# A change to a kernel

A Trainium2 kernel in raw Bass. Each change is traced through the code before it is run; then its result is given, and at the end why.

## The inputs

From the reference program:

~~~python
D_MODEL = 1024
BATCH = 1
SEQ = 1024
DEPTH = 1
GRID_W = 64
CTX_LEN = 256
MLA_HEADS = 8
QK_NOPE = 128
QK_ROPE = 64
V_DIM = 128
Q_LORA = 384
KV_LORA = 256
ROPE_BASE = 10000.0
ROPE_PAIRS = QK_ROPE // 4
Q_BLOCK = 128
ATTN_SCALE = (QK_NOPE + QK_ROPE) ** -0.5
MLA_WIDTH = MLA_HEADS * V_DIM
ML_HEADS = 4
ML_INNER = 1024
ML_HEAD_DIM = ML_INNER // ML_HEADS
QKV_BLOCK = 4
QKV_NBLK = ML_INNER // QKV_BLOCK
CONV_W = 5
CHUNK = 128
N_EXPERTS = 16
EXPERT_FF = 1024
CAP_FACTOR = 2
EPS = 1e-6
IN_SIZES = (Q_LORA, KV_LORA, QK_ROPE, ML_INNER, ML_INNER, D_MODEL, D_MODEL)
IN_DIM = Q_LORA + KV_LORA + QK_ROPE + 2 * ML_INNER + 2 * D_MODEL
DEPTH_2 = 2
D_MIX = D_MODEL
W_F = D_MIX // 4
W_ATT = D_MIX // 4
W_CONV = D_MIX // 4
W_POOL = D_MIX // 4
HEAD_DIM = 64
N_HEADS = W_ATT // HEAD_DIM
N_KV_HEADS = N_HEADS // 2
GQA = N_HEADS // N_KV_HEADS
KV_DIM = N_KV_HEADS * HEAD_DIM
ATT_SCALE = HEAD_DIM ** -0.5
ROPE_FREQS = HEAD_DIM // 4
ROPE_THETA = 10000.0
F_HEADS = 4
def setup_inputs(seed=0):
    out = dict(first_inputs(seed))
    for name, value in second_inputs(seed + 1).items():
        if name != "x":
            out[name + "_2"] = value
    return out
def setup_inputs(seed=0):
    import zlib
    import numpy as np
    out = dict(_drawn_inputs(seed))
    spreads = {}
    factors = {'ctx': 5.923,
     'c_ctx': 4.805,
     'b_mod': 3.984,
     'norm1': 8.0,
     'q_norm': 8.0,
     'w_uq': 4.228,
     'kv_norm': 8.0,
     'conv_b': 8.0,
     'ml_norm': 8.0,
     'ml_skip': 8.0,
     'norm2': 8.0,
     'final_norm': 2.93,
     'ctx_2': 8.0,
     'c_ctx_2': 6.458,
     'b_mod_2': 2.769,
     'q_gain_2': 23.506,
     'k_gain_2': 23.594,
     'conv_b_2': 42.648,
     'pool_scale_2': 10.571}
    for name, (base, spread) in spreads.items():
        noise = np.random.default_rng([zlib.crc32(name.encode()), seed]).standard_normal(out[name].shape)
        drawn = base * np.exp(spread * noise) if base else spread * noise
        out[name] = __import__('jax').numpy.asarray(drawn.astype(out[name].dtype))
    for name, factor in factors.items():
        out[name] = (out[name] * factor).astype(out[name].dtype)
    return out
~~~

## The kernel

This version passes the check below. Parts that the changes do not touch are left out, as marked.

~~~python
from contextlib import ExitStack
import numpy as np
import concourse.bass as bass
from concourse import mybir
F32 = mybir.dt.float32
FR = mybir.dt.float32r
I32 = mybir.dt.int32
U32 = mybir.dt.uint32
ALU = mybir.AluOpType
ACT = mybir.ActivationFunctionType
AX = mybir.AxisListType
ds = bass.ds
P = 128
BANK = 512
D = 1024
KD = D // P
N_LAT, N_CTX = 1024, 256
N_ALL = N_CTX + N_LAT
LT, CT = N_LAT // P, N_CTX // P
# ... lines 20 to 23 left out
HEADS, NOPE, ROPE, VD = 8, 128, 64, 128
# ... lines 25 to 31 left out
N_EXP, FF = 16, 1024
CAP = 2 * N_LAT // N_EXP
FT = FF // P
# ... lines 35 to 39 left out
T_Q, T_K, T_V, T_ZA, T_UF, T_ZF, T_B, T_C, T_H, T_ZC, T_UP, T_ZP = 0, 2, 3, 4, 6, 8, 10, 12, 14, 16, 18, 20
# ... lines 41 to 86 left out
    def sb(self, name, shape, dt=F32):
        return self.enter_context(self.nc.sbuf_tensor(f"{self.tag}_{name}", shape, dt))
    def ps(self, name, shape, dt=F32):
        return self.enter_context(self.nc.psum_tensor(f"{self.tag}_{name}", shape, dt))
    def sem(self, name):
        self.sems.append(self.nc.alloc_semaphore(f"{self.tag}_{name}"))
        return self.sems[-1]
# ... lines 94 to 100 left out
        self.eng, self.sem, self.n, self.base = eng, sem, 0, 0
# ... lines 102 to 105 left out
def accumulate(nc, out, pairs):
    last = len(pairs) - 1
    for n, (lhsT, rhs) in enumerate(pairs):
        mm = nc.tensor.matmul(out, lhsT, rhs, start=n == 0, stop=n == last)
    return mm
# ... lines 111 to 113 left out
    return bass.AP(tensor=ap.tensor, offset=ap.offset, ap=[[0, parts]] + [list(x) for x in ap.ap])
def modulation(nc, g):
    io = g.io
    RING = 6
    MOD_N = 2 * 6 * D
    with Phase(nc, "mod") as ph:
        raw = ph.sb("raw", [P, 2, P])
# ... lines 121 to 125 left out
        tp = ph.ps("tp", [P, 2, BANK])
# ... lines 127 to 130 left out
        w_in = [ph.sem(f"w_in{j}") for j in range(RING)]
# ... lines 132 to 135 left out
        first = [(io["norm1"], 8), (io["q_norm"], 3), (io["kv_norm"], 2), (io["conv_b"], 8), (io["ml_norm"], 8),
                 (io["ml_skip"], 8), (io["conv_w"], 40)]
# ... lines 138 to 227 left out
def normed_transposed(nc, g, tag, segments, norm, mod, at_shift, at_scale, hT, low=None, scratch=None):
    with Phase(nc, tag) as ph:
# ... lines 230 to 237 left out
        SLOTS = 4
        tp = ph.ps("tp", [P, SLOTS, 2, BANK])
# ... lines 240 to 330 left out
    io = g.io
# ... lines 332 to 338 left out
        ps = ph.ps("ps", [P, 2, BANK])
        w_in, cs_in = ph.sem("w_in"), ph.sem("cs_in")
# ... lines 341 to 429 left out
    io = g.io
# ... lines 431 to 447 left out
        high, sum_ready, qp_high, qp_ready = ph.sem("high"), ph.sem("sum_ready"), ph.sem("qp_high"), ph.sem("qp_ready")
# ... lines 449 to 482 left out
                def load(head, j, first):
                    if not first:
                        b, earlier = use(head - 1, PROJ - 1)
                        sp.wait_ge(full[b], earlier + 1)
                    q_cols = io["w_uq"].rearrange("(k p) n -> p k n", p=P)
                    kv_cols = io["w_ukv"].rearrange("(k p) n -> p k n", p=P)
                    sp.dma_start(wq[:, :, 0:QK], q_cols[:, :, ds(head * QK, QK)]).then_inc(wt_in, 16)
                    sp.dma_start(wq[:, :, QK:], q_cols[:, :, ds(head * QK + NOPE, ROPE)]).then_inc(wt_in, 16)
                    sp.dma_start(wkv[:], kv_cols[:, :, ds(head * (NOPE + VD), NOPE + VD)]).then_inc(wt_in, 16)
# ... lines 492 to 553 left out
                def one(head, j, first):
                    project(head, j)
                    if first:
                        for t in range(LAG):
                            scores(head, t, j)
                    for h, t in steps(head, first):
                        scores(head, (t + LAG) % LT, j)
                        pe.wait_ge(p_ready, h * LT + t + 1)
                        turn(h, t, 0)
                        turn(h, t, 1)
                        if first and t == 0:
                            turn(h, t, 2)
                        else:
                            pj = j if h is head and t > 0 else 1 - j
                            turn(h, t, 2, output(before(h, t)[1], pj))
# ... lines 569 to 616 left out
                def one(head, j, first):
                    copy_projections(head, j)
                    if first:
                        exp(head, 0)
                    for h, t in steps(head, first):
                        exp(*after(h, t))
                        copy_turned(h, t, 0)
                        copy_turned(h, t, 1)
                        copy_turned(h, t, 2, None if first and t == 0 else before(h, t))
# ... lines 626 to 672 left out
                def one(head, j, first):
                    split(head, j)
                    if first:
                        maximum(head, 0)
                    for h, t in steps(head, first):
                        maximum(*after(h, t))
                        normalise(h, t)
# ... lines 680 to 685 left out
def credit(eng, sem, n):
    eng.sem_inc(sem, n)
def stream_weights(sp, view, w, w_in, tile_done, segs, width=P):
# ... lines 689 to 709 left out
    io = g.io
# ... lines 711 to 713 left out
        ps = ph.ps("ps", [P, 2, 2, BANK])
        w_in = [ph.sem(f"w_in{j}") for j in range(2)]
# ... lines 716 to 720 left out
                stream_weights(sp, io["w_in"].rearrange("(k p) n -> p k n", p=P), w, w_in, tile_done, segs)
# ... lines 722 to 751 left out
def inner(nc, g):
    io = g.io
    with Phase(nc, "inn") as ph:
        w = ph.sb("w", [P, 2, KD, P])
        cv = ph.sb("cv", [P, 2, W_PAD])
        ps = ph.ps("ps", [P, 2, 3, BANK])
        w_in = [ph.sem(f"w_in{j}") for j in range(2)]
# ... lines 759 to 763 left out
        with nc.Block() as block:
            @block.sync
            def _(sp):
                stream_weights(sp, io["w_in"].rearrange("(k p) n -> p k n", p=P), w, w_in, tile_done, segs)
# ... lines 768 to 802 left out
            def _(dve):
# ... lines 804 to 806 left out
                with dve.Fori(0, KD // 2) as i:
                    for j in range(2):
# ... lines 809 to 811 left out
                        for tp in range(TAPS):
                            src = g.xm[:, ds(t, 1), tp:tp + n_out].rearrange("p o n -> p (o n)")
# ... lines 814 to 821 left out
    io = g.io
# ... lines 823 to 827 left out
        ps = ph.ps("ps", [P, 2, BANK])
# ... lines 829 to 894 left out
def gate_rows(nc, g):
    io = g.io
    with Phase(nc, "gro") as ph:
# ... lines 898 to 907 left out
        tp = ph.ps("tp", [P, 2, BANK])
# ... lines 909 to 915 left out
        with nc.Block() as block:
# ... lines 917 to 962 left out
            def _(dve):
# ... lines 964 to 994 left out
                flat = colp[:].rearrange("p u q r -> p (u q r)")
# ... lines 996 to 1007 left out
def mlstm(nc, g):
    io = g.io
    with Phase(nc, "mls") as ph:
# ... lines 1011 to 1027 left out
        dn = ph.sb("dn", [P, 4, 2])
# ... lines 1029 to 1031 left out
        S, H, U = sb_, hb, ub
# ... lines 1033 to 1061 left out
        with nc.Block() as block:
# ... lines 1063 to 1158 left out
            def _(act):
                act.sem_inc(free[0], 1)
                act.sem_inc(free[1], 1)
                with act.Fori(0, ML_HEADS // 2) as i:
                    for j in range(2):
                        head = 2 * i + j
                        for n, (dst, parts) in enumerate(projections(j)):
                            if n % 2 == 0:
                                act.wait_ge(full[0], head * (PU // 2) + n // 2 + 1)
                                src = U[:, 0, 0, :] if n < 8 else U[:, 0, 0, :].rearrange("p (a n) -> p a n", a=2)
# ... lines 1169 to 1180 left out
            def _(dve):
# ... lines 1182 to 1184 left out
                with dve.Fori(0, ML_HEADS // 2) as i:
# ... lines 1186 to 1188 left out
                    for j in range(2):
                        head = 2 * i + j
                        dve.wait_ge(ld[j], 64 * (i + 1))
                        for n, (dst, parts) in enumerate(projections(j)):
                            if n % 2 == 1:
                                dve.wait_ge(full[1], head * (PU // 2) + n // 2 + 1)
                                src = U[:, 0, 1, :] if n < 8 else U[:, 0, 1, :].rearrange("p (a n) -> p a n", a=2)
                                dve.tensor_copy(dst, src).then_inc(free[1], 1)
                        for u in range(NT):
# ... lines 1198 to 1220 left out
                            if u >= CT:
# ... lines 1222 to 1232 left out
                                for d in range(2):
                                    c = tile_of(u, d) - CT
                                    dst = g.hs[:, c, ds(head * DH, DH)]
                                    first = u - CT < LT // 2
# ... lines 1237 to 1243 left out
def readout(nc, g):
    io = g.io
    with Phase(nc, "rdo") as ph:
# ... lines 1247 to 1252 left out
        tp = ph.ps("tp", [P, 4, BANK])
        ps = ph.ps("ps", [P, 2, 2, BANK])
# ... lines 1255 to 1258 left out
        w_in = [ph.sem(f"w_in{j}") for j in range(2)]
# ... lines 1260 to 1357 left out
def merge(nc, g):
    io = g.io
    with Phase(nc, "mrg") as ph:
# ... lines 1361 to 1365 left out
        h2 = ph.sb("h2", [P, 2, D])
# ... lines 1367 to 1371 left out
        tp = ph.ps("tp", [P, 2, BANK])
        lg = ph.ps("lg", [P, BANK])
        at = ph.ps("at", [P, BANK])
# ... lines 1375 to 1381 left out
        with nc.Block() as block:
# ... lines 1383 to 1396 left out
            def _(pool):
                for n in range(LT):
                    pool.wait_ge(h2_done, n + 1)
                    pool.dma_start(g.x1[n * P:(n + 1) * P, :], x[:, n % 2, :]).then_inc(stored[n % 2], 16)
                    pool.dma_start(g.h2[n * P:(n + 1) * P, :], h2[:, n % 2, :]).then_inc(stored[n % 2], 16)
# ... lines 1402 to 1404 left out
            def _(pe):
# ... lines 1406 to 1412 left out
                def route_tile(n):
# ... lines 1414 to 1422 left out
                    accumulate(nc, lg[:, 0:N_EXP], [(h2T[:, n % 2, k * P:(k + 1) * P], wr[:, k, :])
                                                    for k in range(KD)]).then_inc(logits, 1)
                def turn_aff(n):
                    pe.wait_ge(aff, n + 1)
                    pe.wait_ge(aff_c, n)
                    pe.transpose(at[0:N_EXP, 0:P], pr[:, n % 2, :], g.ident[:]).then_inc(aff_t, 1)
# ... lines 1429 to 1438 left out
            def _(act):
                def probabilities(n):
                    j = n % 2
                    act.wait_ge(nmax, n + 1)
                    act.activation(pr[:, j, :], lg[:, 0:N_EXP], ACT.Exp, bias=st[:, j, 4:5],
                                   accum_out=st[:, j, 5:6]).then_inc(exped, 1)
                for n in range(LT):
# ... lines 1446 to 1452 left out
                    for b in range(2):
                        act.wait_ge(turned, 2 * n + b + 1)
                        act.activation(h2T[:, j, b * BANK:(b + 1) * BANK], tp[:, b, :], ACT.Copy).then_inc(h2t_done, 1)
                probabilities(LT - 1)
            @block.vector
            def _(dve):
# ... lines 1459 to 1461 left out
                def softmax(n):
# ... lines 1463 to 1466 left out
                    step(dve.tensor_reduce(st[:, j, 6:7], lg[:, 0:N_EXP], AX.X, ALU.max))
# ... lines 1468 to 1471 left out
                def copy_aff(n):
                    dve.wait_ge(aff_t, n + 1)
                    dve.tensor_copy(g.affT[:, n * P:(n + 1) * P], at[0:N_EXP, 0:P]).then_inc(aff_c, 1)
                for n in range(LT):
# ... lines 1476 to 1479 left out
                    step(dve.tensor_tensor(h2[:, j, :], acc[:, j].rearrange("p c n -> p (c n)"), g1[:], ALU.mult))
                    dve.wait_ge(x_in[j], 16 * (n // 2 + 1))
                    dve.tensor_tensor(x[:, j, :], x[:, j, :], h2[:, j, :], ALU.add).then_inc(x1_done, 1)
                    dve.wait_ge(squared, n + 1)
                    dve.tensor_scalar(st[:, j, 1:2], st[:, j, 0:1], 1.0 / D, EPS, ALU.mult, ALU.add).then_inc(var_done, 1)
                    dve.wait_ge(root_done, n + 1)
                    step(dve.reciprocal(st[:, j, 3:4], st[:, j, 2:3]))
                    step(dve.scalar_tensor_tensor(h2[:, j, :], x[:, j, :], st[:, j, 3:4], a2[:], ALU.mult, ALU.mult))
                    dve.tensor_tensor(h2[:, j, :], h2[:, j, :], b2[:], ALU.add).then_inc(h2_done, 1)
                    if n:
# ... lines 1490 to 1500 stand in the diff
        val = ph.sb("val", [N_EXP, CAP])
        idx = ph.sb("idx", [N_EXP, CAP], U32)
        idf = ph.sb("idf", [N_EXP, CAP])
        zero = ph.sb("zero", [P, D])
        tp = ph.ps("tp", [P, BANK])
        dve_step, found, turned, cleared, stored = (ph.sem(n) for n in (
            "dve_step", "found", "turned", "cleared", "stored"))
# ... lines 1508 to 1515 stand in the diff
                pool.wait_ge(cleared, 1)
                for n in range(LT):
                    pool.dma_start(g.moe[n * P:(n + 1) * P, :], zero[:]).then_inc(stored, 16)
                pool.wait_ge(stored, 16 * LT)
            @block.vector
            def _(dve):
                step = Steps(dve, dve_step)
                src = g.affT
                for r in range(CAP // 8):
                    cur = g.affT[:, :] if r == 0 else work[:, (r - 1) % 2, :]
                    a = slice(8 * r, 8 * r + 8)
# ... lines 1527 to 1529 left out
                dve.tensor_copy(idf[:], idx[:]).then_inc(found, 1)
                dve.wait_ge(turned, 1)
                step(dve.tensor_copy(g.gval[:], tp[:, 0:N_EXP]))
                step(dve.tensor_copy(g.gidx[:], tp[:, N_EXP:2 * N_EXP]))
            @block.tensor
            def _(pe):
                pe.wait_ge(found, 1)
# ... lines 1537 to 1668 stand in the diff
        g2, fn = ph.sb("g2", [P, D]), ph.sb("fn", [P, D])
        x = ph.sb("x", [P, LT, D])
        y = ph.sb("y", [P, LT, D])
        junk = ph.sb("junk", [P, 2, D])
        st = ph.sb("st", [P, LT, 4])
        loaded = ph.sem("loaded")
        x_in = [ph.sem(f"x_in{n}") for n in range(LT)]
        names = ("x2_done", "squared", "var_done", "root_done", "out_done", "dve_step", "stored")
        x2_done, squared, var_done, root_done, out_done, dve_step, stored = (ph.sem(n) for n in names)
        with nc.Block() as block:
            @block.sync
            def _(sp):
                sp.dma_start(g2[:], spread(g.modrow[0, 5 * D:6 * D])).then_inc(loaded, 16)
                for n in range(LT):
                    sp.dma_start(x[:, n, :], g.x1[n * P:(n + 1) * P, :]).then_inc(x_in[n], 16)
                    sp.dma_start(y[:, n, :], g.moe[n * P:(n + 1) * P, :]).then_inc(x_in[n], 16)
# ... lines 1685 to 1718 left out
def over_tiles(eng, segs, body):
    base = 0
    for col, pairs, chunks in segs:
        for j in range(2):
            body(base + j, j, chunks, col + j * P)
        if pairs > 1:
            with eng.Fori(0, pairs - 1) as i:
# ... lines 1726 to 1729 left out
def parts_of(nc, g, l, last):
    io = g.io
    KH = KD // 2
    with Phase(nc, f"pr{l}") as ph:
        raw = ph.sb("raw", [P, 2, KH, P])
        wh, wl = ph.sb("wh", [P, 2, KH, P], FR), ph.sb("wl", [P, 2, KH, P], FR)
        ps = ph.ps("ps", [P, 2, 3, BANK])
        w_in = [ph.sem(f"w_in{h}") for h in range(2)]
        high, low, used, read_out = (ph.sem(n) for n in ("high", "low", "used", "read_out"))
        segs = [(0, 1, LAT_CHUNKS), (2 * P, 1, ALL_CHUNKS), (4 * P, 9, LAT_CHUNKS)] if last else [(0, 11, ALL_CHUNKS)]
        with nc.Block() as block:
            @block.sync
            def _(sp):
                view = io["w_in_2"][l].rearrange("(h k p) n -> h p k n", p=P, h=2)
                def load(t, j, chunks, col):
                    for h in range(2):
                        wait_count(sp, low, 2 * t + h - 1)
                        sp.dma_start(raw[:, h], view[h][:, :, ds(col, P)]).then_inc(w_in[h], 16)
                over_tiles(sp, segs, load)
            @block.tensor
            def _(pe):
                def multiply(t, j, chunks, col):
                    wait_count(pe, read_out, t - 1)
                    for h in range(2):
                        pe.wait_ge(low, 2 * t + h + 1)
                        for c, (c0, cn) in enumerate(chunks):
                            cols = slice(c0, c0 + cn)
# ... lines 1757 to 1763 left out
                        mm.then_inc(used, 1)
                over_tiles(pe, segs, multiply)
            @block.scalar
            def _(act):
                prev = []
                def read(t, j, chunks):
# ... lines 1770 to 1772 left out
                    act.activation(g.parts[:, ds(t, 1), N_CTX:].rearrange("p o n -> p (o n)"),
                                   ps[:, j, 0:2, :].rearrange("p c n -> p (c n)"), ACT.Copy).then_inc(read_out, 1)
                def step(t, j, chunks, col):
                    for h in range(2):
                        act.wait_ge(w_in[h], 16 * (t + 1))
                        wait_count(act, used, 2 * t + h - 1)
                        act.activation(wh[:, h], raw[:, h], ACT.Copy).then_inc(high, 1)
# ... lines 1780 to 1784 left out
                act.wait_ge(used, 2 * tiles)
                read(tiles - 1, 1, prev[0])
            @block.vector
            def _(dve):
                def step(t, j, chunks, col):
                    for h in range(2):
                        dve.wait_ge(high, 2 * t + h + 1)
                        dve.tensor_tensor(wl[:, h], raw[:, h], wh[:, h].bitcast(F32), ALU.subtract).then_inc(low, 1)
                over_tiles(dve, segs, step)
def queries_keys(nc, g, l, last):
    io = g.io
# ... lines 1796 to 1799 left out
        ps = ph.ps("ps", [P, 2, BANK])
# ... lines 1801 to 1853 left out
def attention_2(nc, g, l, last):
    with Phase(nc, f"at{l}") as ph:
        raw = ph.sb("raw", [P, N_ALL])
# ... lines 1857 to 1868 left out
        scored, maxed, bias_ready, exped, inv_ready, p_ready, raw_in, high, low, z_done, y_done = (
# ... lines 1870 to 1883 left out
        def half(h):
            return slice((h % 2) * HD, (h % 2) * HD + HD)
        with nc.Block() as block:
            @block.sync
            def _(sp):
                for i, (what, h) in enumerate(loads):
                    if i:
                        sp.wait_ge(low, i)
                    for side in range(2):
                        src = g.parts[h * HD:(h + 1) * HD, T_K, :] if what == "k" else \
# ... lines 1894 to 1896 left out
            def _(pe):
# ... lines 1898 to 1910 left out
                def scores(n):
# ... lines 1912 to 1916 left out
                    for c0 in range(0, keys, BANK):
                        cols = slice(c0, min(c0 + BANK, keys))
# ... lines 1919 to 1925 left out
                for n, (h, q0, keys) in enumerate(items):
# ... lines 1927 to 1930 left out
                    for c, (t0, tn) in enumerate(gs):
                        more = n - 1 if c == len(gs) - 1 and n else None
# ... lines 1933 to 2024 left out
def fourier(nc, g, l, name):
    io = g.io
# ... lines 2027 to 2029 left out
    with Phase(nc, f"f{name}{l}") as ph:
# ... lines 2031 to 2037 left out
        flat = bank[:].rearrange("p f s h n -> p (f s h) n")
# ... lines 2039 to 2109 left out
def conv_pool(nc, g, l, streams):
    io = g.io
    CP, PP = 1, 8
    with Phase(nc, f"cp{l}") as ph:
        tc = ph.sb("tc", [P, N_ALL + 3 * CP])
        yc = ph.sb("yc", [P, N_ALL])
        up = ph.sb("up", [P, N_ALL + 3 * PP])
# ... lines 2117 to 2120 left out
        ps = ph.ps("ps", [P, 2, BANK])
        zeroed, loaded, z_done, d_done, y_done, up_ready = (ph.sem(n) for n in (
# ... lines 2123 to 2130 left out
        with nc.Block() as block:
# ... lines 2132 to 2157 left out
            def _(dve):
                step = Steps(dve, dve_step)
                dve.wait_ge(loaded, 16 * (len(streams) + 4))
                for j in range(2):
                    dve.wait_ge(up_ready, j + 1)
                    src, w = up, 1
                    for q in range(2 * j + 2):
# ... lines 2165 to 2172 left out
                        src, w = dst, 2 * w
# ... lines 2174 to 2203 left out
            def _(pe):
                pe.wait_ge(loaded, 16 * (len(streams) + 4))
                for n, (j, (c0, cn)) in enumerate(jobs):
# ... lines 2207 to 2209 left out
                    accumulate(nc, ps[:, n % 2, 0:cn], [(pw[:, j, :], dd[:, j, c0:c0 + cn])]).then_inc(full, 1)
def project_out(nc, g, l, jobs):
    io = g.io
    with Phase(nc, f"po{l}") as ph:
        w = g.wo
        gate = ph.sb("gate", [P, 2, D])
# ... lines 2216 to 2221 left out
        multiplied, y_done, out_done = ph.sem("multiplied"), ph.sem("y_done"), ph.sem("out_done")
        tiles = [(src[t * P:(t + 1) * P, :], dst[t * P:(t + 1) * P, :], s, col + t * P)
                 for src, dst, s, col, n in jobs for t in range(n)]
        with nc.Block() as block:
            @block.sync
            def _(sp):
                for s in range(2):
                    a = (48 + l * 24 + 16) * P
                    sp.dma_start(gate[:, s, :], spread(g.modrow[s, a:a + D])).then_inc(loaded, 16)
                for n, (src, _, _, _) in enumerate(tiles):
                    if n >= 2:
                        sp.wait_ge(out_done, n - 1)
                    sp.dma_start(x[:, n % 2, :], src).then_inc(x_in[n % 2], 16)
# ... lines 2235 to 2242 left out
            def _(pe):
                pe.wait_ge(g.wo_in, 16)
                for n, (_, _, _, col) in enumerate(tiles):
                    if n >= 2:
                        pe.wait_ge(y_done, n - 1)
# ... lines 2248 to 2252 left out
            def _(dve):
                dve.wait_ge(loaded, 32)
                for n, (_, _, s, _) in enumerate(tiles):
# ... lines 2256 to 2259 left out
                    dve.tensor_tensor(y[:, j, :], acc[:, j].rearrange("p c n -> p (c n)"), gate[:, s, :],
                                      ALU.mult).then_inc(y_done, 1)
                    dve.wait_ge(x_in[j], 16 * (n // 2 + 1))
                    dve.wait_ge(y_done, n + 1)
                    dve.tensor_tensor(y[:, j, :], y[:, j, :], x[:, j, :], ALU.add).then_inc(out_done, 1)
def layer(nc, g, l, sb):
    last = l == 1
    x, xc = (g.xb, g.xcb) if last else (g.xa, g.io["ctx_2"])
    streams = [("lat", N_CTX, N_LAT)] if last else [("ctx", 0, N_CTX), ("lat", N_CTX, N_LAT)]
    with ExitStack() as outer:
        g.parts = sb("parts", [P, D_IN2 // P, N_ALL], outer, tag=f"l{l}")
        flat = g.parts[:].rearrange("p t n -> p (t n)")
        with ExitStack() as projecting:
            high, g.hT_low = (sb(n, [P, KD, N_ALL], projecting, dt=FR, tag=f"l{l}") for n in ("h_high", "h_low"))
# ... lines 2274 to 2283 left out
        with Phase(nc, f"wo{l}") as wo:
            g.wo, g.wo_in = flat[:, 0:KD * D].rearrange("p (k n) -> p k n", n=D), wo.sem("wo_in")
# ... lines 2286 to 2292 left out
def program(nc, io, out):
    g = Shared()
    g.io, g.out = io, out
    with ExitStack() as whole:
        def sb(name, shape, stack=whole, dt=F32, tag="g"):
            return stack.enter_context(nc.sbuf_tensor(f"{tag}_{name}", shape, dt))
        def dram(name, shape, dt=F32):
            return nc.dram_tensor("g_" + name, shape, dt).ap()
        g.ident, g.rev, g.ones, g.block64, g.rot = (sb(n, [P, P]) for n in ("ident", "rev", "ones", "block64", "rot"))
# ... lines 2302 to 2314 left out
        g.h2 = dram("h2", [N_LAT, D])
        g.moe = dram("moe", [N_LAT, D])
# ... lines 2317 to 2320 left out
        with ExitStack() as first:
            g.hT = sb("hT", [P, KD, N_ALL], first)
            normed_transposed(nc, g, "n1", [(io["ctx"], CT // 2, 1, 0), (io["x"], LT // 2, 0, N_CTX)],
                              g.pa[:, PA_NORM1:PA_NORM1 + KD], g.mod1, 0, KD, g.hT)
            with ExitStack() as att:
                g.ql = sb("ql", [P, QL, N_LAT], att)
                g.kl = sb("kl", [P, KL, N_ALL], att)
                g.kpe_hi = sb("kpe_hi", [P, N_ALL], att, FR)
                g.kpe_lo = sb("kpe_lo", [ROPE, N_ALL], att, FR)
# ... lines 2330 to 2335 left out
            with ExitStack() as ml:
                g.gts = sb("gts", [P, NT, 16], ml)
                g.cols = sb("cols", [P, NT, 6, 4, 2], ml)
# ... lines 2339 to 2347 left out
                gate_rows(nc, g)
            g.hs = sb("hs", [P, LT, D], first)
            mlstm(nc, g)
            readout(nc, g)
        with ExitStack() as moe:
            g.affT = sb("affT", [N_EXP, N_LAT], moe)
            g.gval = sb("gval", [P, N_EXP], moe)
# ... lines 2355 to 2362 stand in the diff
        for l in range(2):
            layer(nc, g, l, sb)
_IN = ["x", "c", "ctx", "c_ctx", "w_mod", "b_mod", "norm1", "w_in", "q_norm", "w_uq", "kv_norm", "w_ukv", "conv_w",
       "conv_b", "w_qblk", "w_kblk", "w_vblk", "w_gate", "b_gate", "ml_norm", "ml_skip", "w_out", "norm2", "w_router",
       "w_e_gate", "w_e_up", "w_e_down", "final_norm", "c_2", "ctx_2", "c_ctx_2", "w_mod_2", "b_mod_2", "norm_g_2",
       "w_in_2", "q_gain_2", "k_gain_2", "w_fourier_2", "conv_w_2", "conv_b_2", "pool_w_2", "pool_scale_2", "w_out_2"]
_FLAT = {"c", "b_mod", "norm1", "q_norm", "kv_norm", "conv_w", "conv_b", "b_gate", "ml_norm", "ml_skip", "norm2",
         "c_2", "b_mod_2", "norm_g_2", "conv_w_2", "conv_b_2", "pool_scale_2"}
_DROP = {"x", "ctx", "w_mod", "w_in", "w_uq", "w_ukv", "w_qblk", "w_kblk", "w_vblk", "w_gate", "w_out", "w_router",
         "w_e_gate", "w_e_up", "w_e_down", "ctx_2"}
# ... lines 2373 to 2376 left out
    arrays, io = {}, {}
    def give(name, a):
        arrays[f"in_{name}"] = a
        io[name] = nc.dram_tensor(f"in_{name}", a.shape, mybir.dt.from_np(a.dtype), kind="ExternalInput").ap()
# ... lines 2381 to 2389 left out
~~~

## The check

Each version is built for the chip and then run in the instruction-level simulator with its race detector on. The run must end, and the outputs must be finite and agree with the reference within bounds. A version can fail by a data race, a semaphore race, a deadlock, NaN or inf, wrong values, a read of memory that it has not written, or a refusal by the build. The simulator fills memory that was never written with NaN and refuses most reads of bytes that still belong to an earlier tile. The race detector takes semaphore waits and drains, with what follows from them, as order. Queue order serves between TensorE's matmuls and transposes, except in the row-tile case below; on another engine it does not order a compute instruction's write after an earlier compute instruction's read, whatever the distance. It also counts as data races, when nothing orders them, two engines on one PSUM bank and 32-partition quadrant, reads included; two matmuls from different row tiles of one tiling mode into one bank and quadrant; and two Pool instructions in which different Q7 cores both read or both write the same 16 partitions, the cores being counted from each operand's start partition. A wait on an engine's compute instruction covers its earlier compute instructions. Most reads of SBUF or PSUM bytes last written under another tensor's name are refused, padding included.

## Change 1, to the kernel above

~~~diff
--- before.py
+++ after.py
@@ -1490,11 +1490,18 @@
                         softmax(n - 1)
                 softmax(LT - 1)
                 copy_aff(LT - 1)
-def expert_weights(sp, g, e, s):
-    src = g.io[("w_e_gate", "w_e_up")[s % 2] if s < 4 else "w_e_down"].rearrange("e (k p) n -> e p k n", p=P)
-    half = s // 2 if s < 4 else s - 4
-    sp.dma_start(g.we[:, s:s + 1], src[ds(e, 1), :, :, half * BANK:(half + 1) * BANK]
-                 .rearrange("e p k n -> p e k n")).then_inc(g.we_in[s], 16)
+RING = 4
+UNITS = 12 * N_EXP
+POOL_SLOT = RING - 1
+def gate_at(e):
+    return 12 * e - 4 if e else 0
+def up_at(e):
+    return 12 * e + 4
+def down_at(e):
+    return 12 * e + 12 if e < N_EXP - 1 else UNITS - 4
+def expert_unit(sp, g, name, e, u, m):
+    src = g.io[name][e].rearrange("(u k p) n -> u p k n", p=P, k=2)
+    sp.dma_start(g.raw[:, m % RING], src[u]).then_inc(g.raw_in[m % RING], 16)
 def route(nc, g):
     with Phase(nc, "rte") as ph:
         work = ph.sb("work", [N_EXP, 2, N_LAT])
@@ -1508,8 +1515,8 @@
         with nc.Block() as block:
             @block.sync
             def _(sp):
-                for s in range(6):
-                    expert_weights(sp, g, 0, s)
+                for u in range(RING):
+                    expert_unit(sp, g, "w_e_gate", 0, u, u)
             @block.gpsimd
             def _(pool):
                 pool.memset(zero[:], 0.0).then_inc(cleared, 1)
@@ -1537,132 +1544,226 @@
                 pe.transpose(tp[:, 0:N_EXP], val[:], g.ident[0:N_EXP, 0:N_EXP])
                 pe.transpose(tp[:, N_EXP:2 * N_EXP], idf[:], g.ident[0:N_EXP, 0:N_EXP]).then_inc(turned, 1)
 def experts(nc, g):
-    io = g.io
     with Phase(nc, "exp") as ph:
-        w, w_in = g.we, g.we_in
-        ix = ph.sb("ix", [P, 2], U32)
-        xs = ph.sb("xs", [P, D])
-        xsT = ph.sb("xsT", [P, D])
+        raw, raw_in = g.raw, g.raw_in
+        wh, wl = ph.sb("wh", [P, RING, 2, D], FR), ph.sb("wl", [P, RING, 2, D], FR)
+        xs = ph.sb("xs", [P, 2, D])
+        xh, xl = ph.sb("xh", [P, 2, D], FR), ph.sb("xl", [P, 2, D], FR)
         act_a = ph.sb("act_a", [P, FF])
         hid = ph.sb("hid", [P, FF])
-        hidT = ph.sb("hidT", [P, FF])
-        y = ph.sb("y", [P, D])
-        gu = ph.ps("gu", [P, 4, BANK])
-        tp = ph.ps("tp", [P, 2, BANK])
-        dn = ph.ps("dn", [P, 2, BANK])
-        used = [ph.sem(f"used{s}") for s in range(6)]
-        names = ("ix_ready", "gathered", "x_turned", "xt_done", "silu_done", "hid_done", "h_turned", "ht_done",
-                 "y_done", "scattered")
-        to_ready, may_go, y_free = ph.sem("to_ready"), ph.sem("may_go"), ph.sem("y_free")
-        ix_ready, gathered, x_turned, xt_done, silu_done, hid_done, h_turned, ht_done, y_done, scattered = (
-            ph.sem(n) for n in names)
+        hh, hl = ph.sb("hh", [P, FF], FR), ph.sb("hl", [P, FF], FR)
+        y = ph.sb("y", [P, 2, D])
+        gate_ps, up_ps, tp, dn = (ph.ps(n, [P, 2, BANK]) for n in ("gate", "up", "tp", "dn"))
+        flat = lambda ps: ps[:].rearrange("p b n -> p (b n)")
+        names = ("gathered0", "gathered1", "x_turned", "x_high", "x_low", "silu_done", "hid_done", "h_turned",
+                 "h_high", "h_low", "y_done", "scattered", "high", "low", "low_pool", "used")
+        (gathered0, gathered1, x_turned, x_high, x_low, silu_done, hid_done, h_turned, h_high, h_low, y_done,
+         scattered, high, low, low_pool, used) = (ph.sem(n) for n in names)
+        gathered = (gathered0, gathered1)
+        def low_of(m):
+            return (low_pool, m // RING + 1) if m % RING == POOL_SLOT else (low, 3 * (m // RING) + m % RING + 1)
         with nc.Block() as block:
             @block.sync
             def _(sp):
-                with sp.Fori(0, N_EXP - 1) as e:
-                    for s in range(6):
-                        sp.wait_ge(used[s], e + 2)
-                        expert_weights(sp, g, e + 1, s)
+                def load(name, e, u, m):
+                    if m >= RING:
+                        sp.wait_ge(*low_of(m - RING))
+                        expert_unit(sp, g, name, e, u, m)
+                for u in range(4):
+                    load("w_e_gate", 0, u, gate_at(0) + u)
+                for u in range(4):
+                    load("w_e_up", 0, u, up_at(0) + u)
+                for e in range(N_EXP):
+                    if e + 1 < N_EXP:
+                        for u in range(4):
+                            load("w_e_gate", e + 1, u, gate_at(e + 1) + u)
+                    for u in range(4):
+                        load("w_e_down", e, u, down_at(e) + u)
+                    if e + 1 < N_EXP:
+                        for u in range(4):
+                            load("w_e_up", e + 1, u, up_at(e + 1) + u)
             @block.gpsimd
             def _(pool):
                 def gather(e):
-                    if not isinstance(e, int):
-                        pool.wait_ge(x_turned, 2 * e)
-                    if isinstance(e, int):
-                        pool.tensor_copy(ix[:, 0:1], g.gidx[:, e:e + 1]).then_inc(ix_ready, 1)
-                    else:
-                        pool.tensor_copy(ix[:, 0:1], g.gidx[:, ds(e, 1)]).then_inc(ix_ready, 1)
-                    pool.wait_ge(ix_ready, e + 1)
-                    pool.sem_inc(may_go, 1)
-                    pool.indirect_dma_start(xs[:], None, g.h2, bass.IndirectOffsetOnAxis(ix[:, 0:1], 0)
-                                            ).then_inc(gathered, 16)
+                    if e >= 2:
+                        pool.wait_ge(x_turned, e - 1)
+                    pool.indirect_dma_start(xs[:, e % 2, :], None, g.h2, bass.IndirectOffsetOnAxis(g.gidx[:, e:e + 1], 0)
+                                            ).then_inc(gathered[e % 2], 16)
                 def scatter(e):
-                    pool.tensor_copy(ix[:, 1:2], g.gidx[:, ds(e, 1)] if not isinstance(e, int) else g.gidx[:, e:e + 1]
-                                     ).then_inc(to_ready, 1)
-                    pool.wait_ge(to_ready, e + 1)
-                    pool.wait_ge(y_done, e + 2)
-                    pool.sem_inc(may_go, 1)
-                    pool.indirect_dma_start(g.moe, bass.IndirectOffsetOnAxis(ix[:, 1:2], 0), y[:], None,
+                    pool.wait_ge(y_done, e + 1)
+                    if e:
+                        pool.wait_ge(scattered, 16 * e)
+                    pool.indirect_dma_start(g.moe, bass.IndirectOffsetOnAxis(g.gidx[:, e:e + 1], 0), y[:, e % 2, :], None,
                                             compute_op=ALU.add).then_inc(scattered, 16)
-                    pool.wait_ge(scattered, 16 * (e + 1))
-                    pool.sem_inc(y_free, 1)
-                pool.sem_inc(y_free, 1)
+                def low_part(m):
+                    pool.wait_ge(high, m + 1)
+                    pool.tensor_tensor(wl[:, POOL_SLOT], raw[:, POOL_SLOT], wh[:, POOL_SLOT].bitcast(F32),
+                                       ALU.subtract).then_inc(low_pool, 1)
                 gather(0)
-                with pool.Fori(0, N_EXP - 1) as e:
-                    gather(e + 1)
+                gather(1)
+                low_part(3)
+                gather(2)
+                low_part(7)
+                gather(3)
+                for e in range(N_EXP - 1):
+                    low_part(gate_at(e + 1) + 3)
+                    low_part(down_at(e) + 3)
+                    low_part(up_at(e + 1) + 3)
                     scatter(e)
+                    if e + 4 < N_EXP:
+                        gather(e + 4)
+                low_part(UNITS - 1)
                 scatter(N_EXP - 1)
+                pool.wait_ge(scattered, 16 * N_EXP)
             @block.tensor
             def _(pe):
-                for s in range(6):
-                    credit(pe, used[s], 1)
+                def unit(m, u, out, src_high, src_low):
+                    pe.wait_ge(*low_of(m))
+                    for k in range(2):
+                        at = slice((2 * u + k) * P, (2 * u + k + 1) * P)
+                        first, last = u == 0 and k == 0, u == 3 and k == 1
+                        for half in range(2):
+                            cols = slice(half * BANK, (half + 1) * BANK)
+                            nc.tensor.matmul(out[:, half, :], src_high[:, at], wh[:, m % RING, k, cols], start=first, stop=False)
+                            nc.tensor.matmul(out[:, half, :], src_low[:, at], wh[:, m % RING, k, cols], start=False, stop=False)
+                            mm = nc.tensor.matmul(out[:, half, :], src_high[:, at], wl[:, m % RING, k, cols], start=False,
+                                                  stop=last)
+                    mm.then_inc(used, 1)
                 def turn_x(e):
-                    pe.wait_ge(gathered, 16 * (e + 1))
-                    for b in range(2):
-                        for k in range(4):
-                            mm = pe.transpose(tp[:, b, k * P:(k + 1) * P], xs[:, (4 * b + k) * P:(4 * b + k + 1) * P],
-                                              g.ident[:])
-                        mm.then_inc(x_turned, 1)
-                def one(e, more):
-                    pe.wait_ge(xt_done, 2 * e + 2)
-                    pe.wait_ge(hid_done, 2 * e + 1)
-                    for s in range(4):
-                        pe.wait_ge(w_in[s], 16 * (e + 1))
-                        accumulate(nc, gu[:, s, :], [(xsT[:, k * P:(k + 1) * P], w[:, s, k, :])
-                                                     for k in range(KD)]).then_inc(used[s], 1)
-                    pe.wait_ge(hid_done, 2 * e + 3)
-                    for b in range(2):
-                        for k in range(4):
-                            mm = pe.transpose(tp[:, b, k * P:(k + 1) * P], hid[:, (4 * b + k) * P:(4 * b + k + 1) * P],
-                                              g.ident[:])
-                        mm.then_inc(h_turned, 1)
-                    pe.wait_ge(ht_done, 2 * e + 2)
-                    if more:
-                        turn_x(e + 1)
-                    pe.wait_ge(y_done, e + 1)
-                    for b in range(2):
-                        s = 4 + b
-                        pe.wait_ge(w_in[s], 16 * (e + 1))
-                        accumulate(nc, dn[:, b, :], [(hidT[:, k * P:(k + 1) * P], w[:, s, k, :])
-                                                     for k in range(FT)]).then_inc(used[s], 1)
+                    pe.wait_ge(gathered[e % 2], 16 * (e // 2 + 1))
+                    if e == 1:
+                        pe.wait_ge(x_low, 1)
+                    if e >= 2:
+                        pe.wait_ge(h_low, e - 1)
+                    for k in range(KD):
+                        mm = pe.transpose(tp[:, k // 4, (k % 4) * P:(k % 4 + 1) * P], xs[:, e % 2, k * P:(k + 1) * P],
+                                          g.ident[:])
+                    mm.then_inc(x_turned, 1)
+                def turn_hid(e):
+                    pe.wait_ge(hid_done, e + 1)
+                    pe.wait_ge(x_low, min(e + 2, N_EXP))
+                    for k in range(FT):
+                        mm = pe.transpose(tp[:, k // 4, (k % 4) * P:(k % 4 + 1) * P], hid[:, k * P:(k + 1) * P], g.ident[:])
+                    mm.then_inc(h_turned, 1)
+                def gate(e, u):
+                    if u == 0:
+                        pe.wait_ge(x_low, e + 1)
+                        if e:
+                            pe.wait_ge(silu_done, e)
+                    unit(gate_at(e) + u, u, gate_ps, xh[:, e % 2], xl[:, e % 2])
+                def up(e, u):
+                    if u == 0 and e:
+                        pe.wait_ge(hid_done, e)
+                    unit(up_at(e) + u, u, up_ps, xh[:, e % 2], xl[:, e % 2])
+                def down(e, u):
+                    if u == 0:
+                        pe.wait_ge(h_low, e + 1)
+                        if e:
+                            pe.wait_ge(y_done, e)
+                    unit(down_at(e) + u, u, dn, hh, hl)
                 turn_x(0)
-                with pe.Fori(0, N_EXP - 1) as e:
-                    one(e, True)
-                one(N_EXP - 1, False)
+                turn_x(1)
+                for u in range(4):
+                    gate(0, u)
+                for u in range(4):
+                    up(0, u)
+                for e in range(N_EXP - 1):
+                    gate(e + 1, 0)
+                    gate(e + 1, 1)
+                    turn_hid(e)
+                    gate(e + 1, 2)
+                    gate(e + 1, 3)
+                    for u in range(4):
+                        down(e, u)
+                    up(e + 1, 0)
+                    up(e + 1, 1)
+                    if e + 2 < N_EXP:
+                        turn_x(e + 2)
+                    up(e + 1, 2)
+                    up(e + 1, 3)
+                turn_hid(N_EXP - 1)
+                for u in range(4):
+                    down(N_EXP - 1, u)
             @block.scalar
             def _(act):
-                def copy_x(e):
-                    for b in range(2):
-                        act.wait_ge(x_turned, 2 * e + b + 1)
-                        act.activation(xsT[:, b * BANK:(b + 1) * BANK], tp[:, b, :], ACT.Copy).then_inc(xt_done, 1)
-                def one(e, more):
-                    for half in range(2):
-                        act.wait_ge(used[2 * half], e + 2)
-                        act.activation(act_a[:, half * BANK:(half + 1) * BANK], gu[:, 2 * half, :],
-                                       ACT.Silu).then_inc(silu_done, 1)
-                    for b in range(2):
-                        act.wait_ge(h_turned, 2 * e + b + 1)
-                        act.activation(hidT[:, b * BANK:(b + 1) * BANK], tp[:, b, :], ACT.Copy).then_inc(ht_done, 1)
-                    if more:
-                        copy_x(e + 1)
-                copy_x(0)
-                with act.Fori(0, N_EXP - 1) as e:
-                    one(e, True)
-                one(N_EXP - 1, False)
+                def high_part(m):
+                    act.wait_ge(raw_in[m % RING], 16 * (m // RING + 1))
+                    if m >= RING:
+                        act.wait_ge(used, m - RING + 1)
+                    act.activation(wh[:, m % RING], raw[:, m % RING], ACT.Copy).then_inc(high, 1)
+                def high_x(e):
+                    act.wait_ge(x_turned, e + 1)
+                    act.activation(xh[:, e % 2], flat(tp), ACT.Copy).then_inc(x_high, 1)
+                def high_hid(e):
+                    act.wait_ge(h_turned, e + 1)
+                    act.activation(hh[:], flat(tp), ACT.Copy).then_inc(h_high, 1)
+                def silu(e):
+                    act.wait_ge(used, gate_at(e) + 4)
+                    if e:
+                        act.wait_ge(hid_done, e)
+                    act.activation(act_a[:], flat(gate_ps), ACT.Silu).then_inc(silu_done, 1)
+                for m in range(4):
+                    high_part(m)
+                high_x(0)
+                high_x(1)
+                for m in range(4, 8):
+                    high_part(m)
+                silu(0)
+                for e in range(N_EXP):
+                    first = gate_at(e + 1) if e + 1 < N_EXP else UNITS - 4
+                    for n in range(12 if e + 1 < N_EXP else 4):
+                        high_part(first + n)
+                        if n == 1 and 2 <= e + 1 < N_EXP:
+                            high_x(e + 1)
+                        if n == 5:
+                            high_hid(e)
+                        if n == 7:
+                            silu(e + 1)
+                high_hid(N_EXP - 1)
             @block.vector
             def _(dve):
-                dve.sem_inc(hid_done, 1)
-                dve.sem_inc(y_done, 1)
-                with dve.Fori(0, N_EXP) as e:
-                    for half in range(2):
-                        dve.wait_ge(silu_done, 2 * e + half + 1)
-                        dve.wait_ge(used[2 * half + 1], e + 2)
-                        dve.tensor_tensor(hid[:, half * BANK:(half + 1) * BANK], act_a[:, half * BANK:(half + 1) * BANK],
-                                          gu[:, 2 * half + 1, :], ALU.mult).then_inc(hid_done, 1)
-                    dve.wait_ge(used[5], e + 2)
-                    dve.wait_ge(y_free, e + 1)
-                    dve.tensor_scalar(y[:], dn[:].rearrange("p b n -> p (b n)"), g.gval[:, ds(e, 1)], None,
-                                      ALU.mult).then_inc(y_done, 1)
+                def low_part(m):
+                    if m % RING != POOL_SLOT:
+                        dve.wait_ge(high, m + 1)
+                        dve.tensor_tensor(wl[:, m % RING], raw[:, m % RING], wh[:, m % RING].bitcast(F32),
+                                          ALU.subtract).then_inc(low, 1)
+                def low_x(e):
+                    dve.wait_ge(x_high, e + 1)
+                    dve.tensor_tensor(xl[:, e % 2], flat(tp), xh[:, e % 2].bitcast(F32), ALU.subtract).then_inc(x_low, 1)
+                def low_hid(e):
+                    dve.wait_ge(h_high, e + 1)
+                    dve.tensor_tensor(hl[:], flat(tp), hh[:].bitcast(F32), ALU.subtract).then_inc(h_low, 1)
+                def hidden(e):
+                    dve.wait_ge(silu_done, e + 1)
+                    dve.wait_ge(used, up_at(e) + 4)
+                    if e:
+                        dve.wait_ge(h_turned, e)
+                    dve.tensor_tensor(hid[:], act_a[:], flat(up_ps), ALU.mult).then_inc(hid_done, 1)
+                def weighted(e):
+                    dve.wait_ge(used, down_at(e) + 4)
+                    if e >= 2:
+                        dve.wait_ge(scattered, 16 * (e - 1))
+                    dve.tensor_scalar(y[:, e % 2, :], flat(dn), g.gval[:, e:e + 1], None, ALU.mult).then_inc(y_done, 1)
+                for m in range(4):
+                    low_part(m)
+                low_x(0)
+                low_x(1)
+                for m in range(4, 8):
+                    low_part(m)
+                for e in range(N_EXP):
+                    first = gate_at(e + 1) if e + 1 < N_EXP else UNITS - 4
+                    for n in range(12 if e + 1 < N_EXP else 4):
+                        low_part(first + n)
+                        if n == 1 and 2 <= e + 1 < N_EXP:
+                            low_x(e + 1)
+                        if n == 2:
+                            hidden(e)
+                        if n == 5:
+                            low_hid(e)
+                        if n == 10:
+                            weighted(e)
+                low_hid(N_EXP - 1)
+                weighted(N_EXP - 1)
 def moe_out(nc, g):
     io = g.io
     with Phase(nc, "fin") as ph:
@@ -2355,8 +2456,8 @@
             g.gidx = sb("gidx", [P, N_EXP], moe, U32)
             merge(nc, g)
             with Phase(nc, "wts") as wts:
-                g.we = wts.sb("we", [P, 6, KD, BANK])
-                g.we_in = [wts.sem(f"we_in{s}") for s in range(6)]
+                g.raw = wts.sb("raw", [P, RING, 2, D])
+                g.raw_in = [wts.sem(f"raw_in{s}") for s in range(RING)]
                 route(nc, g)
                 experts(nc, g)
         moe_out(nc, g)
~~~

### Trace

1. The hunks in order.
 - Hunk 1 removes `expert_weights`; adds `RING`, `UNITS`, `POOL_SLOT`, `gate_at`, `up_at`, `down_at`, `expert_unit` (one [P, 2, D] unit into `g.raw[:, m % RING]`, +16 on `g.raw_in[m % RING]`).
 - Hunk 2: `route` preloads units 0 to 3.
 - Hunk 3: `experts` is unrolled; high/low float32r splits `wh`/`wl`, `xh`/`xl`, `hh`/`hl`; PSUM `gate`, `up`, `tp`, `dn`, two banks each; Pool takes the low part of slot 3; `xs` and `y` become double.
 - Hunk 4: `g.we` becomes `g.raw`, with four semaphores.

2. Unit numbers. `gate_at(0)=0`, `up_at(0)=4`, `gate_at(1)=8`, `down_at(0)=12`, `up_at(1)=16`, `gate_at(2)=20`. At the end: `gate_at(15)=176`, `down_at(14)=180`, `up_at(15)=184`, `down_at(15)=188`, and `UNITS=192`. The sync queue loads gate 0, up 0, then gate(e+1), down(e), up(e+1), which is 0 to 191 in order. PE uses the same order, with transposes between, so `used` is m+1 after unit m. Units 0 to 3 are skipped in `load` because `expert_unit` stands under `if m >= RING`, and `route` issued them. No gap and no repeat.

3. Is the source view right? `io[name][e]` is [1024, 1024]; "(u k p) n -> u p k n" with k=2, p=128 gives u=4, and `src[u]` is [128, 2, 1024]. PE multiplies rows (2u+k)·128 by `src_high[:, at]` at the same (2u+k)·128. The transposes put block k at bank k//4, column (k%4)·128, which `flat(tp)` reads as k·128. Contraction blocks match.

4. The raw ring. A load of m waits `low_of(m - RING)`. For m=4 that is (low, 1); for m=7 it is (low_pool, 1); for m=191, unit 187 gives (low_pool, 47). VectorE increments `low` for slots 0 to 2 in unit order, so unit 6 is 3·1+2+1=6, its sixth increment. Pool runs units 3, 7, 11, 15, 19, ..., 187, 191: 48 increments. ScalarE reads raw before `high`, which VectorE and Pool wait for, so the load follows every reader. Each `raw_in[s]` has one load in flight, so 16·(m//4+1) is met only by full landings.

5. The `wh`/`wl` ring. `high_part(m)` waits `used >= m-3`, the end of unit m-4 on PE. PE had waited on the low part of m-4, so that reader of `wh` is finished too. `low_part(m)` waits `high >= m+1`, which carries PE's end with `wl` of m-4. PE waits `low_of(m)`, which carries `high`. Both arrays are ordered.

6. Could `tp` be overwritten early, or two engines meet on its banks? ScalarE reads first, VectorE after `x_high` or `h_high`. `turn_x(1)` waits `x_low 1`. `turn_hid(0)` waits `x_low 2`. `turn_x(2)` waits `h_low 1`, `turn_hid(1)` waits `x_low 3`, and so on to `turn_hid(14)` and `turn_hid(15)` at 16. Each wait covers the latest VectorE read, and through it ScalarE's. Closed by `min(e + 2, N_EXP)`.

7. The other PSUM tensors. `gate(e,0)` waits `silu_done e`; `up(e,0)` waits `hid_done e`; `down(e,0)` waits `y_done e`. Readers wait `gate_at(e)+4`, `up_at(e)+4`, `down_at(e)+4`, the last unit of each. Each half has its own bank; `start` is true only at u=0, k=0 for the first product of each half, so no `first_mm` clears a neighbour's group, which the Trainium skill's PSUM page gives as the danger. 4 × 2 banks is all 8, as in the old `gu` 4, `tp` 2, `dn` 2.

8. SBUF operands reused across experts. `high_x(2)` writes `xh[:, 0]` after `x_turned 3`; `turn_x(2)` follows `up(1,1)` on PE, and thus all of gate(0) and up(0), which had waited `x_low 1`. `xl` is reached through `x_high`. `high_hid(1)` waits `h_turned 2`, behind down(0) on PE, itself behind `h_low 1`. `hid` waits `h_turned e`; `act_a` waits `hid_done e`. All write-after-read pairs have a wait.

9. Gathers. `gather(e)` waits `x_turned e-1`, the turn of e-2, which was the last reader of that `xs` half. `gathered[e % 2]` counts 16·(e//2+1), and the next gather on a parity starts only after PE consumed the previous one, so no other DMA can fill the count. `g.gidx` was written in `route` under the same name.

10. Scatters. `scatter(e)` waits `y_done e+1` and `scattered 16e`, so accumulates to `g.moe` never overlap, which the Trainium skill's DMA page demands. `weighted(e)` waits `16*(e - 1)`, the landing of scatter e-2, the last reader of that `y` half; scatter e-1 is issued only past the same value. The last wait is 256. The dropped `may_go` increments were waited on by nobody, and `merge` issues Pool DMAs straight after a wait.

11. Deadlock, start. Pool runs gather 0, 1, low 3, gather 2 (`x_turned 1`), low 7, gather 3 (`x_turned 2`). ScalarE does high 0 to 3, `high_x(0)`, `high_x(1)`, then 4 to 7, needing `used` 1 to 4. PE turns x 0, waits `x_low 1`, turns x 1, runs gate 0; unit 3 needs `low_pool 1`, already ahead. `silu(0)` needs `used 4`. Progress holds.

12. Deadlock, e=0 (first=8). `high_part(12)` and `(13)` need `used` 9 and 10, given by gate(1,0) and gate(1,1). `hidden(0)` at n=2 needs `used 8` and `silu_done 1`. `turn_hid(0)` then runs, `high_hid(0)` at n=5, `low_hid(0)` at n=5, and down(0,0) passes. `silu(1)` at n=7 needs `used 12` and `hid_done 1`, both before down finishes. `weighted(0)` at n=10 needs `used 16`; low 18 before it needs `high 19`, hence `used 15`. Pool's `scatter(0)` stands after low 19, so up(1,3) is not held by it, and `gather(4)` needs `x_turned 3`, after up(1,1).

13. Deadlock, middle and end. At e=1, `high_x(2)` at n=1 follows high 21 (`used 18`, up(1,1)); `turn_x(2)` comes right after that on PE, and gate(2,0) waits `x_low 3` only later. At e=15 high 188 to 191 need `used` 185 to 188, all of up(15). `hidden(15)` at n=2 lets `turn_hid(15)` go, then `high_hid(15)`, `low_hid(15)`, down(15), `weighted(15)` at `used 192`. Nothing waits in a circle.

14. Operands. VectorE takes at most one PSUM input in `low_x`, `low_hid`, `hidden`. Pool's `tensor_tensor` reads and writes SBUF only, all from partition 0, so the same Q7 core serves the same partitions. The Trainium skill does not say that writing float32r from Pool is refused. VectorE does the same write in `parts_of`. This remains open.

15. Space. `raw` 32 KiB, `wh`+`wl` 64, `xs` 8, `xh`+`xl` 16, `act_a`+`hid` 8, `hh`+`hl` 8, `y` 8: 144 KiB. `layer` fits `parts` of 110 KiB with two 40 KiB arrays beside the lasting tensors, 190 KiB, so 144 plus `affT` and the small ones fits.

16. Values. Three products keep high·high, low·high and high·low; only low·low is dropped, which is of the order of the rounding of the low parts. `parts_of` makes its weight parts the same way.

17. Weighing. No unordered access, no unmet wait and no miscounted unit was found. The riskiest new access is Pool's write of `wl[:, 3]` against PE's earlier reads, closed by `act.wait_ge(used, m - RING + 1)` through `high`. What remains is the build's acceptance of Pool's float32r output and of the indirect DMAs on slices. The forecast is a pass.

Verdict before the run: it passes the check (chance of passing: 79 in 100).

### Result

The version passed the check. It also gave the right result on a Trainium2 chip.

## Why change 1 passed

A near version failed with a data race:

~~~text
RaceCondition: Single-core race (core 0)
WRITE(exp_ix) without proper synchronization with prior op READ(exp_ix) that updates exp_gathered0 to 16, but this WRITE only waited on exp_gathered0 >= 0 since its last clear or decrement (293 increments before that are not counted).
Prior Instruction I-9517 :  PL DMACopy out=[dt.float32@exp_xs_set:[[2048, 128], [1, 1024]]] in=[dt.float32@g_h2_set:[[1024, 1024], [1, 1024]], dt.uint32@exp_ix_set:[[2, 128], [1, 1]], R[Pool_last_index_9515]] queue=qPoolDynamic mode=Copy oob_is_err=True cce_op=AluOpType.bypass single_packet=False ant_dge_precooked=False  update:S[exp_gathered0]+=16
[cut]
~~~

From that version to this one (the hunks that bear on the fault; one other is left out):

~~~diff
--- before.py
+++ after.py
@@ -1548,5 +1548,4 @@
         raw, raw_in = g.raw, g.raw_in
         wh, wl = ph.sb("wh", [P, RING, 2, D], FR), ph.sb("wl", [P, RING, 2, D], FR)
-        ix = ph.sb("ix", [P, 2], U32)
         xs = ph.sb("xs", [P, 2, D])
         xh, xl = ph.sb("xh", [P, 2, D], FR), ph.sb("xl", [P, 2, D], FR)
@@ -1589,15 +1588,11 @@
                     if e >= 2:
                         pool.wait_ge(x_turned, e - 1)
-                    pool.tensor_copy(ix[:, 0:1], g.gidx[:, e:e + 1]).then_inc(ix_ready, 1)
-                    pool.wait_ge(ix_ready, e + 1)
-                    pool.indirect_dma_start(xs[:, e % 2, :], None, g.h2, bass.IndirectOffsetOnAxis(ix[:, 0:1], 0)
+                    pool.indirect_dma_start(xs[:, e % 2, :], None, g.h2, bass.IndirectOffsetOnAxis(g.gidx[:, e:e + 1], 0)
                                             ).then_inc(gathered[e % 2], 16)
                 def scatter(e):
-                    pool.tensor_copy(ix[:, 1:2], g.gidx[:, e:e + 1]).then_inc(to_ready, 1)
-                    pool.wait_ge(to_ready, e + 1)
                     pool.wait_ge(y_done, e + 1)
                     if e:
                         pool.wait_ge(scattered, 16 * e)
-                    pool.indirect_dma_start(g.moe, bass.IndirectOffsetOnAxis(ix[:, 1:2], 0), y[:, e % 2, :], None,
+                    pool.indirect_dma_start(g.moe, bass.IndirectOffsetOnAxis(g.gidx[:, e:e + 1], 0), y[:, e % 2, :], None,
                                             compute_op=ALU.add).then_inc(scattered, 16)
                 def low_part(m):
~~~

The easiest place to break was the row index of the indirect DMAs. They now read `g.gidx[:, e:e + 1]`, which `route` writes once with `step(dve.tensor_copy(g.gidx[:], ...))`. Nothing printed in `experts` writes it, so a DMA still reading its index has no later write to meet.

The near version staged every gather's index in one column with `pool.tensor_copy(ix[:, 0:1], g.gidx[:, e:e + 1])`. The only earlier wait, `pool.wait_ge(x_turned, e - 1)`, starts at e = 2. The message names a READ of `exp_ix` by I-9517, which raises `exp_gathered0` to 16, so it is gather 0. The WRITE waited only on `exp_gathered0 >= 0`; its instruction is cut, but likely it is gather 1's copy. Gather 2's copy is covered against gather 0's read, since `x_turned` 1 follows gather 0's landing, but that wait does not cover gather 1's read of the same column. The rule is the checker's, from the message: a compute instruction's write must be ordered after the completion of an earlier DMA that reads the same bytes.

In the kernel before the change the same copies were safe. A gather after the first waited `x_turned` at `2 * e`, so the previous gather had landed and been turned, and each scatter ended with `pool.wait_ge(scattered, 16 * (e + 1))`. The near version's scatter copy stood before its `scattered` wait, so it likely raced as well.

The trace in hindsight. The forecast was right. Step 9 came nearest: it found that `g.gidx` "was written in `route` under the same name", but did not ask what removing the staging copy prevents or whether anything rewrites the index; step 17 ranked the `wl` reuse as riskiest instead.

Step 6 is false at the end: "Each wait covers the latest VectorE read". Before `turn_hid(15)` the latest reader of `tp` is `low_hid(14)`, which follows `low_x(15)`, so `x_low` 16 does not cover it. `down(14, 0)` had waited `h_low` 15, and `hid_done` 16 covers it too.

The pass settles the doubts of steps 14 and 17: Pool's float32r output and the indirect DMAs on slices were accepted.

To carry over. When waits are loosened so that several indirect DMAs may be in flight, check whether each one's index column is rewritten before that DMA completes. An index table written once beforehand has no such write.
